# A change to a kernel

A Trainium2 kernel in raw Bass. Each change is traced through the code before it is run; then its result is given, and at the end why.

## The inputs

From the reference program:

~~~python
D_MODEL = 1024
BATCH = 1
SEQ = 256
DEPTH = 2
DEC_BATCH = 8
DEC_SEQ = 4
PAST_LEN = 2048
PAGE_SIZE = 128
N_META = 16
POOL_WINDOWS = (2, 4, 8, 16)
N_POOL_GROUPS = len(POOL_WINDOWS)
POOL_GROUP = D_MODEL // N_POOL_GROUPS
POOL_CTX = max(POOL_WINDOWS) - 1
CONV_WIDTH = 31
CONV_CTX = CONV_WIDTH - 1
D_FF = ((8 * D_MODEL // 3 + 255) // 256) * 256
N_EXPERTS = 8
TOP_K = 2
N_POOL_LAYERS = (DEPTH + 1) // 2
N_CONV_LAYERS = DEPTH // 2
DEEPNORM_ALPHA = float((2 * DEPTH) ** 0.25)
DEEPNORM_BETA = float((8 * DEPTH) ** -0.25)
LN_EPS = 1e-5
kernel_name = "hybrid_pool_conformer_deepnorm_moe_step"
_drawn_inputs = setup_inputs
def setup_inputs(seed: int = 0) -> dict:
    key = jax.random.key(seed)
    ks = jax.random.split(key, 32)
    n = lambda k, shape, s: jax.random.normal(k, shape, jnp.float32) * s
    D, F, E = D_MODEL, D_FF, N_EXPERTS
    NP, NC = N_POOL_LAYERS, N_CONV_LAYERS
    return {
        "x_prompt": n(ks[0], (BATCH, SEQ, D), 1.0),
        "x_sample": n(ks[1], (DEC_BATCH, DEC_SEQ, D), 1.0),
        "state_pool": n(ks[2], (NP, DEC_BATCH, POOL_CTX, D), 1.0),
        "state_conv": n(ks[3], (NC, DEC_BATCH, CONV_CTX, D), 0.5),
        "meta": n(ks[4], (N_META, D), 1.0),
        "pool_w": n(ks[5], (NP, N_POOL_GROUPS, POOL_GROUP, POOL_GROUP), DEEPNORM_BETA * POOL_GROUP ** -0.5),
        "pool_scale": 1.0 + n(ks[6], (NP, D), 0.1),
        "conv_w1": n(ks[7], (NC, D, 2 * D), D ** -0.5),
        "conv_b1": n(ks[8], (NC, 2 * D), 0.02),
        "conv_dw": n(ks[9], (NC, CONV_WIDTH, D), CONV_WIDTH ** -0.5),
        "conv_dw_b": n(ks[10], (NC, D), 0.02),
        "conv_ln_g": 1.0 + n(ks[11], (NC, D), 0.05),
        "conv_ln_b": n(ks[12], (NC, D), 0.02),
        "conv_w2": n(ks[13], (NC, D, D), DEEPNORM_BETA * D ** -0.5),
        "conv_b2": n(ks[14], (NC, D), 0.02),
        "ln_mix_g": 1.0 + n(ks[15], (DEPTH, D), 0.05),
        "ln_mix_b": n(ks[16], (DEPTH, D), 0.02),
        "ln_ffn_g": 1.0 + n(ks[17], (DEPTH, D), 0.05),
        "ln_ffn_b": n(ks[18], (DEPTH, D), 0.02),
        "ffn_w_gate": n(ks[19], (NP, D, F), D ** -0.5),
        "ffn_w_up": n(ks[20], (NP, D, F), D ** -0.5),
        "ffn_w_down": n(ks[21], (NP, F, D), DEEPNORM_BETA * F ** -0.5),
        "moe_router": n(ks[22], (NC, D, E), D ** -0.5),
        "moe_w_gate": n(ks[23], (NC, E, D, F), D ** -0.5),
        "moe_w_up": n(ks[24], (NC, E, D, F), D ** -0.5),
        "moe_w_down": n(ks[25], (NC, E, F, D), DEEPNORM_BETA * F ** -0.5),
    }
def setup_inputs(seed=0):
    import zlib
    import numpy as np
    out = dict(_drawn_inputs(seed))
    spreads = {}
    factors = {'conv_b1': 2.691,
     'conv_dw_b': 3.008,
     'conv_ln_g': 2.682,
     'conv_ln_b': 10.099,
     'conv_b2': 4.054}
    for name, (base, spread) in spreads.items():
        noise = np.random.default_rng([zlib.crc32(name.encode()), seed]).standard_normal(out[name].shape)
        drawn = base * np.exp(spread * noise) if base else spread * noise
        out[name] = __import__('jax').numpy.asarray(drawn.astype(out[name].dtype))
    for name, factor in factors.items():
        out[name] = (out[name] * factor).astype(out[name].dtype)
    return out
~~~

## The kernel

This version passes the check below. Parts that the changes do not touch are left out, as marked.

~~~python
from contextlib import ExitStack
import concourse.bass as bass
from concourse import mybir
F32 = mybir.dt.float32
F32R = mybir.dt.float32r
I32 = mybir.dt.int32
U32 = mybir.dt.uint32
ALU = mybir.AluOpType
ACT = mybir.ActivationFunctionType
AX = mybir.AxisListType
P = 128
RAW = 11
# ... lines 13 to 16 left out
def build_trunk(nc, x_prompt, x_sample, state_pool, state_conv, meta, pool_w, pool_scale, conv_w1,
# ... lines 18 to 21 left out
    D = x_prompt.shape[2]
    KC = D // P
    SEQ = x_prompt.shape[1]
    SB, ST_ = x_sample.shape[:2]
    META = meta.shape[0]
    PCTX = state_pool.shape[2]
    CCTX = state_conv.shape[2]
    TAPS = conv_dw.shape[1]
    F = ffn_w_gate.shape[2]
    E = moe_router.shape[2]
    NPR = META + SEQ
    NS = SB * ST_
    NT = NPR + NS
    NM = SEQ + NS
    ALPHA = float(4) ** 0.25
    HALF = D // 2
    TW = 256
    TR = 2
    NJ = F // TW
    FC = F // P
    IN_ROWS = (P, P, NT - 2 * P)
    OUT_ROWS = (P, P, NM - 2 * P)
# ... lines 44 to 47 left out
    NW2 = D // TW
    T_MOE = T_W2 + NW2
    TE = 3 * NJ
    assert TE % RAW == 0 and TE % SPLIT == 0
    with ExitStack() as ctx:
# ... lines 53 to 69 left out
        ident = const("ident", [P, P])
        mean_mat = const("mean_mat", [P, P])
        ones = const("ones", [P, P])
        before = const("before", [P, P])
        slot_no = const("slot_no", [P, P])
        vec = const("vec", [P, 104 + KC * TAPS])
        eps = const("eps", [P, 1])
        router = const("router", [P, KC, E])
        logits = const("logits", [P, 3, E])
# ... lines 79 to 81 left out
        prob = const("prob", [P, 3, 4])
        pick1 = const("pick1", [P, 3, E])
        pick2 = const("pick2", [P, 3, E])
        taken = const("taken", [P, 3, E])
        gate = const("gate", [P, 3, 1 + E])
        slot_of = const("slot_of", [P, 3, E + 1])
        most = const("most", [P, 1])
        most_i = const("most_i", [P, 1], I32)
# ... lines 90 to 101 left out
        zT = area("zT", [P, KC, NT], F32, 0)
# ... lines 103 to 117 left out
        vrows = at("vrows", [P, 3, P], F32, slot(10))
# ... lines 119 to 124 left out
        UP = CCTX + NPR
        UEXT = UP + SB * (CCTX + ST_)
# ... lines 127 to 142 left out
        acc = area("acc", [P, 3, D], F32, M0 + 24576)
# ... lines 144 to 151 left out
        sel_t = area("sel_t", [P, NM], F32R, M1 + 12288)
        g_row = area("g_row", [P, D], F32, M1 + 13440)
        b_row = area("b_row", [P, D], F32, M1 + 17536)
        yy_hi = area("yy_hi", [P, D], F32R, 0)
        yy_lo = area("yy_lo", [P, D], F32R, 4096)
        sel = area("sel", [P, 3, P], F32R, 8192)
        ps = [ctx.enter_context(nc.psum_tensor(f"bank{i}", [P, 512], F32)) for i in range(8)]
        def sem(name):
            return ctx.enter_context(nc.semaphore(name))
# ... lines 161 to 164 left out
        vec_landed = sem("vec_landed")
        router_landed = sem("router_landed")
# ... lines 167 to 172 left out
        tile_used = sem("tile_used")
        consts_ready = sem("consts_ready")
        ctx_zeroed = sem("ctx_zeroed")
        turned = sem("turned")
        evac_v = sem("evac_v")
        evac_a = sem("evac_a")
# ... lines 179 to 182 left out
        resid_ready = sem("resid_ready")
        scaled = sem("scaled")
        pooled = sem("pooled")
        z_done = sem("z_done")
        mean_done = sem("mean_done")
# ... lines 188 to 192 left out
        y_done = sem("y_done")
        gains_ready = sem("gains_ready")
        xhi_done = sem("xhi_done")
        xlo_done = sem("xlo_done")
# ... lines 197 to 200 left out
        down_done = sem("down_done")
# ... lines 202 to 211 left out
        prod_done = sem("prod_done")
        prod_used = sem("prod_used")
        routed = sem("routed")
        gap_ready = sem("gap_ready")
        exp_done = sem("exp_done")
# ... lines 217 to 222 stand in the diff
        gathered = sem("gathered")
        xg_hi_done = sem("xg_hi_done")
        xg_lo_done = sem("xg_lo_done")
        h_turned = sem("h_turned")
        ht_hi_done = sem("ht_hi_done")
# ... lines 228 to 231 left out
        yy_lo_done = sem("yy_lo_done")
# ... lines 233 to 240 left out
        V_SCALE, V_B1, V_DWB, V_CG, V_CB, V_B2, V_MG, V_MB, V_FG, V_FB, V_DW = (
            0, 8, 24, 32, 40, 48, 56, 72, 88, 96, 104)
        def v(col):
            return vec[:, col:col + 1]
# ... lines 245 to 249 left out
        uext_s = uext[:, :, UP:UEXT].rearrange("p c (j b) -> p c b j", b=SB)
        dw_cols = vec[:, V_DW:V_DW + KC * TAPS].rearrange("p (k c) -> p k c", c=KC)
        norms = [
            (lambda c: zT[:, c, :], NT, V_MG, V_MB),
            (lambda c: zT[:, c, :], NT, V_FG, V_FB),
# ... lines 255 to 263 stand in the diff
        T_CONVJ = N_IN
        T_UJ = T_CONVJ + len(CONV_JOBS)
        T_XJ = T_UJ + len(U_JOBS)
        A_IN = 5
        A_CONV = A_IN + len(CONV_JOBS)
        A_U = A_CONV + len(U_JOBS)
# ... lines 270 to 275 stand in the diff
        ACT_DIAGS = (5, 7)
        def diag_slot(j):
            return (T_W2 + j) % SPLIT
        block = ctx.enter_context(nc.Block())
        @block.sync
        def _(sp):
            def load(t, src, dst):
                if t >= RAW:
                    sp.wait_ge(split_ready, t - RAW + 1)
# ... lines 285 to 290 stand in the diff
            sp.dma_start(poolw[:], pool_w[0].rearrange("g (c p) e -> p g c e", p=P)).then_inc(poolw_landed, 16)
# ... lines 292 to 297 stand in the diff
                for k in range(2):
                    lo = k * D + i * TW
                    load(T_W1 + 2 * i + k, conv_w1[0, :, lo:lo + TW].rearrange("(c p) f -> p c f", p=P), wide)
            sp.wait_ge(jlo_done, NJ)
            for i in range(2):
                sp.dma_start(sconv[0:4 * CCTX, i, :],
# ... lines 304 to 306 left out
            def expert_tile(e, j):
# ... lines 308 to 314 left out
                if kind == 2:
                    src = moe_w_down[0].rearrange("e (j r) f -> (e j) r f", r=TW)[bass.ds(e * NJ + i, 1)]
# ... lines 317 to 319 left out
            def load_expert(n, e, j):
                t = T_MOE + j
                sp.wait_ge(split_ready, n * TE + (t - RAW + 1))
                src, dst = expert_tile(e, j) if j < TE else expert_tile((e + 1) % E, j - TE)
# ... lines 324 to 363 left out
        def _(pool):
# ... lines 365 to 384 left out
            for step in plan:
                j = int(step[1])
                if step[0] == "d":
                    q, k0, k1 = DIAGS[j]
                    if j < SPLIT:
                        pool.wait_ge(tile_used, T_W2 + j - SPLIT + 1)
# ... lines 391 to 393 left out
                    pool.tensor_tensor(out, ident[:].unsqueeze(1).to_broadcast([P, k1 - k0, P]),
                                       dw_lo[:, k0:k1, q - Q0:q - Q0 + 1].to_broadcast([P, k1 - k0, P]),
                                       ALU.mult).then_inc(diag_lo_done, 1)
                else:
                    if j == 0:
                        pool.wait_ge(u_done, KC)
                        pool.wait_ge(tile_used, T_W2)
# ... lines 401 to 406 left out
                    pool.tensor_tensor(prod[:, j % 2].rearrange("p (b t) k -> p b t k", b=SB), windows, taps,
                                       ALU.mult).then_inc(prod_done, 1)
            pool.wait_ge(var_done, 4)
            pool.memset(xn_hi[:, 2, :].bitcast(F32), 0.0).then_inc(ctx_zeroed, 1)
            pool.memset(xn_lo[:, 2, :].bitcast(F32), 0.0).then_inc(ctx_zeroed, 1)
        N_CONSTS = 10
        @block.scalar
        def _(act):
# ... lines 415 to 432 stand in the diff
                    if t >= SPLIT:
                        act.wait_ge(tile_used, t - SPLIT + 1)
                else:
                    act.wait_ge(raw_landed[t % RAW], n * (16 * TE // RAW) + 16 * (t // RAW + 1))
                    act.wait_ge(tile_used, n * TE + (t - SPLIT + 1))
                act.copy(w_hi[t % SPLIT][:], raw[t % RAW][:]).then_inc(hi_ready, 1)
            n_evac = 0
            for job, (i, half) in enumerate(IN_JOBS):
                c0 = half * 4
                src = ps[job % 8][:, :].rearrange("p (c n) -> p c n", c=4)
                if i == "pool":
                    act.wait_ge(turned, job + 1)
# ... lines 445 to 447 left out
                    last.then_inc(evac_a, 1)
                elif half == 1 and i in (0, 1):
                    act.wait_ge(turned, job + 1)
                    act.copy(pext[:, c0:c0 + 4, PCTX + P * i:PCTX + P * (i + 1)], src).then_inc(evac_a, 1)
                elif half == 1 and i == 2:
                    act.wait_ge(turned, job + 1)
# ... lines 454 to 469 left out
            def norm(L, following):
                z, n, g, b = norms[L]
                preload(ACT.Sqrt)
                for c in range(KC):
                    act.wait_ge(xc_done, KC * L + c + 1)
                    act.activation(sq[:, c, 0:n], z(c), ACT.Square).then_inc(sq_done, 1)
                act.wait_ge(var_done, L + 1)
                act.activation(rs[:, 0:n], ps[1][:, 0:n], ACT.Sqrt, bias=eps[:, 0:1]).then_inc(std_done, 1)
                preload(following)
# ... lines 479 to 515 left out
            for k, (i, half) in enumerate(CONV_JOBS):
                act.wait_ge(turned, T_CONVJ + k + 1)
                src = ps[2 + k][:, :].rearrange("p (c n) -> p c n", c=4)
# ... lines 519 to 565 left out
            for k, (part, half) in enumerate(U_JOBS):
                act.wait_ge(turned, T_UJ + k + 1)
                n = (CCTX, NS)[part]
                act.copy(unat[0:n, part, half * HALF:(half + 1) * HALF],
                         ps[U_BANKS[k]][0:n, :]).then_inc(evac_a, 1)
# ... lines 571 to 581 left out
            for c in range(KC):
                act.wait_ge(yg_done, KC * 3 + c + 1)
                act.activation(norms[3][0](c), norms[3][0](c), ACT.Identity,
                               bias=v(norms[3][3] + c)).then_inc(y_done, 1)
            for k, (i, half) in enumerate(X_JOBS):
                n = OUT_ROWS[i]
                act.wait_ge(turned, T_XJ + k + 1)
                if i == 2:
# ... lines 590 to 599 stand in the diff
                    act.wait_ge(gathered, 2 * g + (k + 1))
                    act.copy(xg_hi[:, 4 * k:4 * k + 4, :],
                             ps[1 + 2 * k][:, :].rearrange("p (c n) -> p c n", c=4)).then_inc(xg_hi_done, 1)
            def one_pass(r):
                xg_evac(r * RTOT)
                with act.Fori(0, E) as e:
                    n = r * E + e
                    t0 = n * TE
                    def silu(j, gate_tile):
                        act.wait_ge(tile_used, t0 + (T_MOE + gate_tile + 1))
                        act.wait_ge(h_done, n * NJ + (FC + j))
                        act.activation(sgn[:], ps[j % 2][:, 0:TW], ACT.Silu).then_inc(silu_done, 1)
                    def turn_evac(j):
                        act.wait_ge(h_turned, n * NJ + (j + 1))
# ... lines 614 to 631 left out
                    act.wait_ge(tile_used, t0 + (T_MOE + TE))
                    for k in range(2):
                        act.copy(yy_hi[:, k * HALF:(k + 1) * HALF], ps[6 + k][:, :]).then_inc(yy_hi_done, 1)
            one_pass(0)
            act.wait_ge(flag_ready, 1)
# ... lines 637 to 644 left out
            for i in range(3):
                n = OUT_ROWS[i]
                act.wait_ge(fin_recip, i + 1)
                act.activation(acc[0:n, i, :], acc[0:n, i, :], ACT.Identity, scale=std3[0:n, i:i + 1],
                               bias=shift3[0:n, i:i + 1]).then_inc(fin_norm, 1)
        @block.tensor
        def _(pe):
            pe.wait_ge(consts_ready, N_CONSTS)
# ... lines 653 to 671 stand in the diff
                    for c in range(4):
                        last = pe.transpose(dst[:, c, 0:n], xin[0:n, i, (c0 + c) * P:(c0 + c + 1) * P], ident[0:n, 0:n])
                last.then_inc(turned, 1)
# ... lines 675 to 691 stand in the diff
                        pe.wait_ge(z_done, Z_BEFORE[L] + 1)
# ... lines 693 to 699 stand in the diff
                last.then_inc(var_done, 1)
            def feature_block(banks, n, t, blocks, x_base=None):
                wh, wl = wide(w_hi[t % SPLIT]), wide(w_lo[t % SPLIT])
                for c in range(KC):
                    if x_base is not None:
                        pe.wait_ge(xlo_done, x_base + c + 1)
                    for bank, s in zip(banks, blocks):
                        cols = slice(s * P, (s + 1) * P)
# ... lines 708 to 712 left out
            for i in range(NJ):
                for kind in range(2):
# ... lines 715 to 723 left out
                    last.then_inc(tile_used, 1)
            pe.wait_ge(h_done, FC)
            for i in range(NJ):
# ... lines 727 to 729 left out
                wh, wl = tall(w_hi[t % SPLIT]), tall(w_lo[t % SPLIT])
                for s in range(TR):
                    for c in range(KC):
                        cols = slice(c * P, (c + 1) * P)
                        for k, (w, x) in enumerate(((wh, h_hi), (wh, h_lo), (wl, h_hi))):
# ... lines 735 to 743 stand in the diff
            for k, (i, half) in enumerate(CONV_JOBS):
                n = 4 * CCTX
                for c in range(4):
                    f = 4 * half + c
                    last = pe.transpose(ps[2 + k][:, c * P:c * P + n], sconv[0:n, i, f * P:(f + 1) * P], ident[0:n, 0:n])
                last.then_inc(turned, 1)
            pe.wait_ge(evac_a, A_CONV)
            for i in range(NW1 // 2):
                for kind in range(2):
# ... lines 753 to 761 left out
                    last.then_inc(tile_used, 1)
            pe.wait_ge(u_done, KC)
            for k, (part, half) in enumerate(U_JOBS):
                dst = ps[U_BANKS[k]]
                for c in range(4):
                    f = 4 * half + c
                    src = uext[:, f, UP - CCTX:UP] if part == 0 else uext[:, f, UP + CCTX * SB:UEXT]
                    n = (CCTX, NS)[part]
                    last = pe.transpose(dst[0:n, c * P:(c + 1) * P], src, ident[:])
                last.then_inc(turned, 1)
            for j, (q, k0, k1) in enumerate(DIAGS):
# ... lines 773 to 776 left out
                for k in range(k0, k1):
                    cols = slice((k - k0) * P, (k - k0 + 1) * P)
                    for m, (w, x) in enumerate(((w_hi, uc_hi), (w_hi, uc_lo), (w_lo, uc_hi))):
                        last = pe.matmul(ps[2 + c][:, 0:SEQ], w[diag_slot(j)][:, cols], x[:, c, k:k + SEQ],
                                         start=(k == 0 and m == 0), stop=(k == TAPS - 1 and m == 2))
                last.then_inc(diag_used, 1)
            pe.wait_ge(evac_a, A_U)
            norm(2)
# ... lines 785 to 803 stand in the diff
                    last = pe.transpose(ps[(3 + k) % 8][0:n, c * P:(c + 1) * P],
                                        zT[:, f, META + P * i:META + P * i + n], ident[:])
                last.then_inc(turned, 1)
            pe.wait_ge(mask_ready, 1)
# ... lines 808 to 819 stand in the diff
                    for c in range(4):
                        f = (4 * k + c) * P
                        for m in range(6):
                            x, i = (xn_hi, xn_lo)[m % 2], m // 2
                            last = pe.matmul(ps[1 + 2 * k][:, c * P:(c + 1) * P], x[:, i, f:f + P], sel[:, i, :],
                                             start=(m == 0), stop=(m == 5))
                    last.then_inc(gathered, 1)
            def scatter(y_count):
                pe.wait_ge(yy_lo_done, y_count)
                for k in range(6):
                    i, half = k // 2, k % 2
# ... lines 831 to 835 left out
            def one_pass(r):
                gather(r * RTOT)
                with pe.Fori(0, E) as e:
# ... lines 839 to 855 left out
                    def down(j, t):
# ... lines 857 to 859 left out
                        for s in range(TR):
                            for half in range(2):
                                cols = slice(half * HALF, (half + 1) * HALF)
# ... lines 863 to 911 left out
        def _(dve):
            steps = [0]
            def link(ins):
                steps[0] += 1
                ins.then_inc(dve_step, 1)
                dve.wait_ge(dve_step, steps[0])
            def lo(t, n=None):
                dve.wait_ge(hi_ready, t + 1 if n is None else n * TE + (t + 1))
                dve.tensor_tensor(w_lo[t % SPLIT][:], raw[t % RAW][:], w_hi[t % SPLIT][:],
                                  ALU.subtract).then_inc(split_ready, 1)
            for job, (i, half) in enumerate(IN_JOBS):
                src = ps[job % 8][:, :].rearrange("p (c n) -> p c n", c=4)
                if half == 0 and i in (0, 1):
                    dve.wait_ge(turned, job + 1)
                    dve.tensor_copy(pext[:, 0:4, PCTX + P * i:PCTX + P * (i + 1)], src).then_inc(evac_v, 1)
                elif half == 0 and i == 2:
                    dve.wait_ge(turned, job + 1)
                    dve.tensor_copy(pext[:, 0:4, PCTX + 2 * P:PCTX + NPR], src[:, :, 0:META])
                    for c in range(4):
                        last = dve.tensor_copy(pext_s[:, c, :, PCTX:PCTX + ST_],
                                               src[:, c, META:META + NS].rearrange("p (b j) -> p b j", b=SB))
                    last.then_inc(evac_v, 1)
# ... lines 934 to 945 stand in the diff
                cur, other, have = win_a, win_b, 2
                link(dve.tensor_tensor(cur[:, :, 1:PEXT], x[:, :, 1:PEXT], x[:, :, 0:PEXT - 1], ALU.add))
                while have < w:
                    lo_col = 2 * have - 1
                    link(dve.tensor_tensor(other[:, :, lo_col:PEXT], cur[:, :, lo_col:PEXT],
                                           cur[:, :, lo_col - have:PEXT - have], ALU.add))
# ... lines 952 to 955 left out
                for c in range(2):
                    link(dve.tensor_tensor(out[:, c, 0:w], cur[:, c, PCTX:PCTX + w], recip[:, 0:w], ALU.mult))
                    link(dve.tensor_tensor(out[:, c, 0:w], out[:, c, 0:w], x[:, c, PCTX:PCTX + w], ALU.subtract))
                    cur_s = cur[:, c, PCTX + NPR:PEXT].rearrange("p (b j) -> p b j", b=SB)[:, :, PCTX:PCTX + ST_]
                    last = dve.scalar_tensor_tensor(
# ... lines 961 to 973 stand in the diff
                    lo(T_W2)
                dve.wait_ge(mean_done, L + 1)
                dve.wait_ge(z_done, Z_BEFORE[L] + (KC if L != 2 else 1))
                if L == 2:
# ... lines 978 to 983 stand in the diff
                def low(c):
                    dve.wait_ge(xhi_done, KC * L + c + 1)
                    if L < 2:
                        dve.wait_ge(yg_done, KC * L + c + 1)
                        ins = dve.scalar_tensor_tensor(out=x_lo[:, c, 0:n], in0=z(c), scalar=v(b + c),
                                                       in1=x_hi[:, c, 0:n], op0=ALU.add, op1=ALU.subtract)
                    else:
                        ins = dve.tensor_tensor(x_lo[:, c, 0:n], z(c), x_hi[:, c, 0:n], ALU.subtract)
                    ins.then_inc(xlo_done, 1)
                for c in range(KC):
                    dve.scalar_tensor_tensor(out=z(c), in0=z(c), scalar=v(g + c), in1=rs[:, 0:n],
                                             op0=ALU.mult, op1=ALU.mult).then_inc(yg_done, 1)
                    if L < 3 and c >= 1:
                        low(c - 1)
                if L < 3:
                    low(KC - 1)
            dve.wait_ge(z_done, KC)
            dve.tensor_scalar(vec[:, V_SCALE:V_SCALE + KC], vec[:, V_MB:V_MB + KC], ALPHA, None, ALU.mult)
            dve.scalar_tensor_tensor(out=vec[:, V_B2:V_B2 + KC], in0=vec[:, V_FB:V_FB + KC], scalar=ALPHA,
                                     in1=vec[:, V_B2:V_B2 + KC], op0=ALU.mult, op1=ALU.add).then_inc(gains_ready, 1)
# ... lines 1004 to 1038 left out
            def convolve(pair, count):
                for _ in range(count):
                    for q in (2 * pair, 2 * pair + 1):
                        k = taps_done[q]
                        out, src = cacc[:, q, 0:SEQ], uext[:, q, META + k:META + k + SEQ]
                        if k == 0:
                            ins = dve.tensor_scalar(out, src, v(V_DW + q), v(V_DWB + q), ALU.mult, ALU.add)
                        else:
                            dve.wait_ge(conv_step, len(convolved) - convolved[::-1].index(q))
                            ins = dve.scalar_tensor_tensor(out=out, in0=src, scalar=v(V_DW + KC * k + q), in1=out,
# ... lines 1049 to 1052 left out
            for i in range(NW1 // 2):
# ... lines 1054 to 1060 left out
                for s in range(2):
                    q = 2 * i + s
                    dve.wait_ge(sig_done, q + 1)
                    src = ps[2 * (q % 4)]
# ... lines 1065 to 1071 left out
            for c in range(NPE):
                dve.wait_ge(uc_hi_done, c + 1)
                dve.tensor_tensor(uc_lo[:, c, :], uext[:, Q0 + c, META:META + UW], uc_hi[:, c, :],
                                  ALU.subtract).then_inc(uc_lo_done, 1)
            def sum_windows(c):
                dve.wait_ge(prod_done, c + 1)
                dve.tensor_reduce(cacc[:, c, SEQ:NM], prod[:, c % 2], AX.X, ALU.add).then_inc(prod_used, 1)
# ... lines 1079 to 1083 left out
            dve.tensor_tensor(cacc[:, :, SEQ:NM], cacc[:, :, SEQ:NM],
                              vec[:, V_DWB:V_DWB + KC].unsqueeze(2).to_broadcast([P, KC, NS]), ALU.add).then_inc(z_done, 1)
# ... lines 1086 to 1088 left out
            for i in range(NW2):
                lo(T_W2 + 2 + i)
                dve.wait_ge(tile_used, T_W2 + i + 1)
                for s in range(2):
                    q = 2 * i + s
                    dve.wait_ge(scaled, KC + q + 1)
                    dve.tensor_tensor(zT[:, q, META:NT], zT[:, q, META:NT], ps[q][:, 0:NM], ALU.add).then_inc(z_done, 1)
            norm(3)
# ... lines 1097 to 1103 stand in the diff
            link(last)
            for i in range(3):
                last = dve.max_index(top_i[:, i, :], top_v[:, i, :], logits[:, i, :])
            link(last)
            dve.tensor_tensor(prob[:, :, 0:1], top_v[:, :, 1:2], top_v[:, :, 0:1], ALU.subtract).then_inc(gap_ready, 1)
            link(dve.tensor_copy(top_f[:], top_i[:, :, 0:2]))
            for i in range(3):
                for k, pick in enumerate((pick1, pick2)):
                    last = dve.tensor_scalar(pick[:, i, :], slot_no[:, 0:E], top_f[:, i, k:k + 1], None, ALU.is_equal)
            link(last)
            for i in range(3):
# ... lines 1115 to 1151 stand in the diff
                if i == 2:
                    dve.wait_ge(ctx_zeroed, 4)
# ... lines 1154 to 1159 stand in the diff
                    n = OUT_ROWS[i]
                    cols = slice(half * HALF, (half + 1) * HALF)
                    dve.wait_ge(spread, done + (k + 1))
                    dve.scalar_tensor_tensor(out=acc[0:n, i, cols], in0=ps[SCATTER_BANKS[k]][0:n, :],
                                             scalar=gate[0:n, i, bass.ds(col, 1)], in1=acc[0:n, i, cols],
                                             op0=ALU.mult, op1=ALU.add).then_inc(summed, 1)
            def xg_low(g):
                for k in range(2):
                    dve.wait_ge(xg_hi_done, 2 * g + (k + 1))
                    dve.tensor_tensor(xg_lo[:, 4 * k:4 * k + 4, :],
                                      ps[1 + 2 * k][:, :].rearrange("p (c n) -> p c n", c=4),
                                      xg_hi[:, 4 * k:4 * k + 4, :], ALU.subtract).then_inc(xg_lo_done, 1)
            def one_pass(r):
                xg_low(r * RTOT)
                with dve.Fori(0, E) as e:
                    n = r * E + e
                    def mult(j, up_tile):
                        dve.wait_ge(silu_done, n * NJ + (FC + j + 1))
                        dve.wait_ge(tile_used, n * TE + (T_MOE + up_tile + 1))
                        dve.tensor_tensor(hn[:], sgn[:], ps[2 + j % 2][:, 0:TW], ALU.mult).then_inc(h_done, 1)
                    def turn_low(j):
                        dve.wait_ge(ht_hi_done, n * NJ + (j + 1))
                        dve.tensor_tensor(ht_lo[:], ps[4 + j % 2][:, 0:TR * P].rearrange("p (c n) -> p c n", c=TR),
                                          ht_hi[:], ALU.subtract).then_inc(ht_lo_done, 1)
# ... lines 1184 to 1186 left out
                    dve.wait_ge(h_done, n * NJ + (FC + 1))
                    add_scattered(e, r * SCAT + e * 6, range(4))
                    for j in range(1, NJ):
                        g = 3 * j - 1
                        lo(T_MOE + g + 2, n)
                        if j == 1:
                            add_scattered(e, r * SCAT + e * 6, range(4, 6))
                        turn_low(j - 1)
                        lo(T_MOE + g + 3, n)
                        mult(j, g + 1)
# ... lines 1197 to 1203 stand in the diff
                    for k in range(2):
                        dve.wait_ge(yy_hi_done, n * 2 + (k + 1))
                        cols = slice(k * HALF, (k + 1) * HALF)
                        dve.tensor_tensor(yy_lo[:, cols], ps[6 + k][:, :], yy_hi[:, cols],
                                          ALU.subtract).then_inc(yy_lo_done, 1)
                dve.wait_ge(yy_lo_done, (r * E + E) * 2 + 2)
                add_scattered(E, r * SCAT + 6 * E, range(6))
                dve.wait_ge(summed, r * SCAT + SCAT)
            dve.wait_ge(acc_ready, 6)
            one_pass(0)
            dve.wait_ge(flag_ready, 1)
            largest = dve.value_load(most_i[0:1, 0:1], min_val=0, max_val=NM)
            with dve.If(largest > P):
                with dve.Fori(1, 3) as r:
                    dve.wait_ge(gathered, r * (2 * RTOT))
# ... lines 1219 to 1225 stand in the diff
                for k in range(2):
                    last = dve.bn_stats(stats[0:n, i, k, :], acc[0:n, i, k * HALF:(k + 1) * HALF])
                link(last)
                dve.bn_aggr(mv[0:n, i, :], stats[0:n, i, :, :].rearrange("p a b -> p (a b)")).then_inc(fin_stats, 1)
            for i in range(3):
# ... lines 1231 to 1233 left out
                dve.scalar_tensor_tensor(out=shift3[0:n, i:i + 1], in0=mv[0:n, i, 0:1], scalar=-1.0,
                                         in1=std3[0:n, i:i + 1], op0=ALU.mult, op1=ALU.mult).then_inc(fin_recip, 1)
            dve.wait_ge(rows_landed, 32)
            for i in range(3):
                n = OUT_ROWS[i]
                dve.wait_ge(fin_norm, i + 1)
                dve.tensor_tensor(acc[0:n, i, :], acc[0:n, i, :], g_row[0:n, :], ALU.mult).then_inc(fin_g, 1)
                dve.wait_ge(fin_g, i + 1)
                dve.tensor_tensor(acc[0:n, i, :], acc[0:n, i, :], b_row[0:n, :], ALU.add).then_inc(fin_out, 1)
# ... lines 1243 to 1264 left out
~~~

## The check

Each version is built for the chip and then run in the instruction-level simulator with its race detector on. The run must end, and the outputs must be finite and agree with the reference within bounds. A version can fail by a data race, a semaphore race, a deadlock, NaN or inf, wrong values, a read of memory that it has not written, or a refusal by the build. The simulator fills memory that was never written with NaN and refuses most reads of bytes that still belong to an earlier tile.

## Change 1, to the kernel above

~~~diff
--- before.py
+++ after.py
@@ -217,6 +217,7 @@
         slots_moved = sem("slots_moved")
         mask_ready = sem("mask_ready")
         placed = sem("placed")
+        counted = sem("counted")
         flag_ready = sem("flag_ready")
         acc_ready = sem("acc_ready")
         sel_ready = sem("sel_ready")
@@ -255,9 +256,9 @@
             (lambda c: cacc[:, c, :], NM, V_CG, V_CB),
             (lambda c: zT[:, c, META:NT], NM, V_MG + KC, V_MB + KC),
         ]
-        IN_JOBS = [(i, half) for i in range(3) for half in range(2)] + [("pool", 0), ("pool", 1), ("vec", 0)]
-        VEC_JOB = len(IN_JOBS) - 1
-        N_IN = len(IN_JOBS)
+        IN_JOBS = [(i, half) for i in range(3) for half in range(2)] + [("pool", 0), ("pool", 1)]
+        VEC_BANK = 7
+        N_IN = len(IN_JOBS) + 1
         CONV_JOBS = [(i, half) for i in range(2) for half in range(2)]
         U_JOBS = [(part, half) for part in range(2) for half in range(2)]
         X_JOBS = [(i, half) for i in range(3) for half in range(2)]
@@ -270,6 +271,7 @@
         RTOT = E + 1
         SCAT = 6 * (E + 1)
         SCATTER_BANKS = (1, 4, 5, 3, 6, 7)
+        MEAN_AHEAD = 4
         U_BANKS = (6, 7, 0, 1)
         Z_BEFORE = (0, KC, 2 * KC, 2 * KC + 1)
         DIAGS = [(q, k0, min(k0 + 16, TAPS)) for q in range(Q0, KC) for k0 in (0, 16)]
@@ -285,6 +287,19 @@
                 elif t == FIRST_BORROWED:
                     sp.wait_ge(z_done, KC)
                 sp.dma_start(dst(raw[t % RAW]), src).then_inc(raw_landed[t % RAW], 16)
+            def load_vectors():
+                rows = [(pool_scale[0:1], 1), (conv_b1[0:1], 2), (conv_dw_b[0:1], 1), (conv_ln_g[0:1], 1),
+                        (conv_ln_b[0:1], 1), (conv_b2[0:1], 1), (ln_mix_g, 2), (ln_mix_b, 2),
+                        (ln_ffn_g[0:1], 1), (ln_ffn_b[0:1], 1)]
+                r0 = 0
+                for src, k in rows:
+                    sp.dma_start(vrows[r0:r0 + KC * k, 0, :],
+                                  src.rearrange("a (c p) -> (a c) p", p=P)).then_inc(vec_landed, 16)
+                    r0 += KC * k
+                dw_rows = conv_dw[0].rearrange("k (c p) -> (k c) p", p=P)
+                for i in range(2):
+                    sp.dma_start(vrows[0:124, 1 + i, :], dw_rows[124 * i:124 * i + 124, :]).then_inc(vec_landed, 16)
+                sp.dma_start(router[:], moe_router[0].rearrange("(c p) e -> p c e", p=P)).then_inc(router_landed, 16)
             sp.dma_start(xin[META:P, 0, :], x_prompt[0, 0:P - META, :]).then_inc(x_landed[0], 16)
             sp.dma_start(xin[:, 1, :], x_prompt[0, P - META:2 * P - META, :]).then_inc(x_landed[1], 16)
             sp.dma_start(xin[META:META + NS, 2, :], x_sample.rearrange("b t d -> (b t) d")).then_inc(x_landed[2], 16)
@@ -292,6 +307,8 @@
             for i in range(NJ):
                 for k, w in ((0, ffn_w_gate), (1, ffn_w_up)):
                     load(2 * i + k, w[0, :, i * TW:(i + 1) * TW].rearrange("(c p) f -> p c f", p=P), wide)
+                if i == 0:
+                    load_vectors()
             for i in range(NJ):
                 load(T_DOWN + i, ffn_w_down[0, i * TW:(i + 1) * TW, :].rearrange("(c p) f -> p c f", p=P), tall)
             for i in range(NW1 // 2):
@@ -415,18 +432,6 @@
             act.dma_start(xin[0:META, 0, :], meta).then_inc(x_landed[0], 16)
             act.dma_start(xin[0:META, 2, :], x_prompt[0, 2 * P - META:SEQ, :]).then_inc(x_landed[2], 16)
             act.dma_start(spool[0:SB * PCTX, :], state_pool[0].rearrange("b j d -> (b j) d")).then_inc(spool_landed, 16)
-            rows = [(pool_scale[0:1], 1), (conv_b1[0:1], 2), (conv_dw_b[0:1], 1), (conv_ln_g[0:1], 1),
-                    (conv_ln_b[0:1], 1), (conv_b2[0:1], 1), (ln_mix_g, 2), (ln_mix_b, 2),
-                    (ln_ffn_g[0:1], 1), (ln_ffn_b[0:1], 1)]
-            r0 = 0
-            for src, k in rows:
-                act.dma_start(vrows[r0:r0 + KC * k, 0, :],
-                              src.rearrange("a (c p) -> (a c) p", p=P)).then_inc(vec_landed, 16)
-                r0 += KC * k
-            dw_rows = conv_dw[0].rearrange("k (c p) -> (k c) p", p=P)
-            for i in range(2):
-                act.dma_start(vrows[0:124, 1 + i, :], dw_rows[124 * i:124 * i + 124, :]).then_inc(vec_landed, 16)
-            act.dma_start(router[:], moe_router[0].rearrange("(c p) e -> p c e", p=P)).then_inc(router_landed, 16)
             def hi(t, n=None):
                 if n is None:
                     act.wait_ge(raw_landed[t % RAW], 16 * (t // RAW + 1))
@@ -590,10 +595,13 @@
                     act.wait_ge(ctx_zeroed, 4)
                 cols = slice(half * HALF, (half + 1) * HALF)
                 act.copy(xn_hi[0:n, i, cols], ps[(3 + k) % 8][0:n, :]).then_inc(xhi_done, 1)
-                act.mul(acc[0:n, i, cols], ps[(3 + k) % 8][0:n, :], ALPHA).then_inc(acc_ready, 1)
             act.wait_ge(gap_ready, 1)
             act.activation(prob[:, :, 1:2], prob[:, :, 0:1], ACT.Exp).then_inc(exp_done, 1)
             preload(ACT.Silu)
+            for k, (i, half) in enumerate(X_JOBS):
+                n = OUT_ROWS[i]
+                act.mul(acc[0:n, i, half * HALF:(half + 1) * HALF], ps[(3 + k) % 8][0:n, :],
+                        ALPHA).then_inc(acc_ready, 1)
             act.wait_ge(u_stored, 16 * (1 + ST_))
             def xg_evac(g):
                 for k in range(2):
@@ -653,19 +661,11 @@
             for job, (i, half) in enumerate(IN_JOBS):
                 c0 = half * 4
                 dst = ps[job % 8][:, :].rearrange("p (c n) -> p c n", c=4)
-                if job >= 8:
-                    pe.wait_ge(evac_v, job - 7)
                 if i == "pool":
                     pe.wait_ge(spool_landed, 16)
                     n = SB * PCTX
                     for c in range(4):
                         last = pe.transpose(dst[:, c, 0:n], spool[0:n, (c0 + c) * P:(c0 + c + 1) * P], ident[0:n, 0:n])
-                elif i == "vec":
-                    pe.wait_ge(vec_landed, 16 * 12)
-                    pe.transpose(ps[0][:, 0:104], vrows[0:104, 0, :], ident[0:104, 0:104])
-                    for k in range(2):
-                        last = pe.transpose(ps[0][:, 104 + 124 * k:228 + 124 * k], vrows[0:124, 1 + k, :],
-                                            ident[0:124, 0:124])
                 else:
                     pe.wait_ge(x_landed[i], 16 if i == 1 else 32)
                     n = IN_ROWS[i]
@@ -675,17 +675,23 @@
             pe.wait_ge(poolw_landed, 16)
             pe.wait_ge(evac_a, A_IN)
             for g in range(4):
+                if g == 3:
+                    pe.wait_ge(vec_landed, 16 * 12)
+                    pe.transpose(ps[VEC_BANK][:, 0:104], vrows[0:104, 0, :], ident[0:104, 0:104])
+                    for k in range(2):
+                        last = pe.transpose(ps[VEC_BANK][:, 104 + 124 * k:228 + 124 * k], vrows[0:124, 1 + k, :],
+                                            ident[0:124, 0:124])
+                    last.then_inc(turned, 1)
+                    pe.wait_ge(evac_v, 4)
                 pe.wait_ge(d_ready, g + 1)
                 for e in range(2):
                     for c in range(2):
                         last = pe.matmul(ps[2 * g + e][:, 0:NT], poolw[:, g, c, e * P:(e + 1) * P],
                                          dT[:, 2 * g + c, :], start=(c == 0), stop=(c == 1))
                     last.then_inc(pooled, 1)
-            def norm(L):
+            def mean_part(L, chunks):
                 z, n, g, b = norms[L]
-                if L == 1 or L == 3:
-                    pe.wait_ge(z_done, Z_BEFORE[L] + 2)
-                for c in range(KC):
+                for c in chunks:
                     if L != 2:
                         pe.wait_ge(z_done, Z_BEFORE[L] + c + 1)
                     elif c == 0:
@@ -693,7 +699,13 @@
                     elif c >= Q0:
                         pe.wait_ge(conv_out, c - Q0 + 1)
                     last = pe.matmul(ps[0][:, 0:n], mean_mat[:], z(c), start=(c == 0), stop=(c == KC - 1))
-                last.then_inc(mean_done, 1)
+                    if c == KC - 1:
+                        last.then_inc(mean_done, 1)
+            def norm(L):
+                z, n, g, b = norms[L]
+                mean_part(L, range((0, MEAN_AHEAD, 0, MEAN_AHEAD)[L], KC))
+                if L == 1 or L == 3:
+                    pe.wait_ge(z_done, Z_BEFORE[L] + 2)
                 for c in range(KC):
                     pe.wait_ge(sq_done, KC * L + c + 1)
                     last = pe.matmul(ps[1][:, 0:n], mean_mat[:], sq[:, c, 0:n], start=(c == 0), stop=(c == KC - 1))
@@ -735,9 +747,15 @@
                             last = pe.matmul(ps[c][:, 0:NT], w[:, s, cols], x[i % 2][:, s, :],
                                              start=(i == 0 and s == 0 and k == 0),
                                              stop=(i == NJ - 1 and s == TR - 1 and k == 2))
-                        if i == NJ - 1 and s == TR - 1 and c < KC - 1:
-                            last.then_inc(down_done, 1)
-                last.then_inc(tile_used, 1)
+                        if i == NJ - 1 and s == TR - 1:
+                            if c < KC - 1:
+                                last.then_inc(down_done, 1)
+                            else:
+                                last.then_inc(tile_used, 1)
+                            if c >= KC - MEAN_AHEAD:
+                                mean_part(1, [c - KC + MEAN_AHEAD])
+                if i < NJ - 1:
+                    last.then_inc(tile_used, 1)
             norm(1)
             pe.wait_ge(sconv_landed, 32)
             pe.wait_ge(z_done, 2 * KC)
@@ -785,19 +803,23 @@
             for i in range(NW2):
                 t = T_W2 + i
                 pe.wait_ge(split_ready, t + 1)
+                if i == NW2 - 1:
+                    mean_part(3, range(MEAN_AHEAD))
                 last = feature_block((ps[2 * i], ps[2 * i + 1]), NM, t, (0, 1), 2 * KC if i == 0 else None)
                 last.then_inc(tile_used, 1)
             norm(3)
             pe.wait_ge(router_landed, 16)
-            pe.wait_ge(y_done, 2 * KC)
             pe.wait_ge(z_done, Z_BEFORE[3] + KC)
-            for i in range(3):
-                n = OUT_ROWS[i]
-                for c in range(KC):
-                    last = pe.matmul(ps[2][0:n, i * E:(i + 1) * E], zT[:, c, META + P * i:META + P * i + n],
+            for c in range(KC):
+                pe.wait_ge(y_done, KC + c + 1)
+                for i in range(3):
+                    n = OUT_ROWS[i]
+                    last = pe.matmul(ps[i][0:n, 0:E], zT[:, c, META + P * i:META + P * i + n],
                                      router[:, c, :], start=(c == 0), stop=(c == KC - 1))
             last.then_inc(routed, 1)
             for k, (i, half) in enumerate(X_JOBS):
+                if k == 5:
+                    pe.wait_ge(gap_ready, 1)
                 n = OUT_ROWS[i]
                 for c in range(4):
                     f = 4 * half + c
@@ -808,12 +830,13 @@
             for i in range(3):
                 for k in range(i + 1):
                     n = OUT_ROWS[k]
-                    pe.matmul(ps[1][:, i * E:(i + 1) * E], (before if k == i else ones)[0:n, :], taken[0:n, k, :],
+                    last = pe.matmul(ps[1][:, i * E:(i + 1) * E], (before if k == i else ones)[0:n, :], taken[0:n, k, :],
                               start=(k == 0), stop=(k == i))
+            last.then_inc(placed, 1)
             for k in range(3):
                 n = OUT_ROWS[k]
                 last = pe.matmul(ps[1][:, 3 * E:4 * E], ones[0:n, :], taken[0:n, k, :], start=(k == 0), stop=(k == 2))
-            last.then_inc(placed, 1)
+            last.then_inc(counted, 1)
             def gather(g):
                 pe.wait_ge(sel_ready, g + 1)
                 for k in range(2):
@@ -934,12 +957,21 @@
             dve.wait_ge(consts_ready, N_CONSTS)
             link(dve.tensor_scalar(recip[:], slot_no[:, 0:16], 1.0, None, ALU.add))
             link(dve.reciprocal(recip[:], recip[:]))
-            dve.wait_ge(turned, VEC_JOB + 1)
-            dve.tensor_copy(vec[:], ps[0][:, 0:104 + KC * TAPS]).then_inc(evac_v, 1)
-            dve.wait_ge(evac_v, 4)
-            dve.wait_ge(evac_a, A_IN)
+            def residual(chunks):
+                for c in chunks:
+                    dve.wait_ge(pooled, c + 1)
+                    dve.scalar_tensor_tensor(out=zT[:, c, :], in0=ps[c][:, 0:NT], scalar=v(V_SCALE + c),
+                                             in1=zT[:, c, :], op0=ALU.mult, op1=ALU.add).then_inc(z_done, 1)
+            dve.wait_ge(evac_v, 3)
             dve.wait_ge(ctx_zeroed, 1)
             for g, w in enumerate(WINDOWS):
+                dve.wait_ge(evac_a, A_IN - 1 if g < 2 else A_IN)
+                if g == 3:
+                    dve.wait_ge(turned, N_IN)
+                    dve.tensor_copy(vec[:], ps[VEC_BANK][:, 0:104 + KC * TAPS]).then_inc(evac_v, 1)
+                    dve.wait_ge(evac_v, 4)
+                    dve.wait_ge(resid_ready, 1)
+                    residual(range(4))
                 x = pext[:, 2 * g:2 * g + 2, :]
                 if g:
                     dve.wait_ge(d_ready, g)
@@ -961,13 +993,9 @@
                         out=out[:, c, NPR:NT].rearrange("p (b j) -> p b j", b=SB), in0=cur_s, scalar=1.0 / w,
                         in1=pext_s[:, 2 * g + c, :, PCTX:PCTX + ST_], op0=ALU.mult, op1=ALU.subtract)
                 last.then_inc(d_ready, 1)
-            dve.wait_ge(resid_ready, 1)
-            for c in range(KC):
-                dve.wait_ge(pooled, c + 1)
-                dve.scalar_tensor_tensor(out=zT[:, c, :], in0=ps[c][:, 0:NT], scalar=v(V_SCALE + c), in1=zT[:, c, :],
-                                         op0=ALU.mult, op1=ALU.add).then_inc(z_done, 1)
+            residual((4, 5))
             lo(0)
-            lo(1)
+            residual((6, 7))
             def norm(L):
                 z, n, g, b = norms[L]
                 if L == 2:
@@ -978,6 +1006,8 @@
                     dve.wait_ge(conv_out, NPE)
                 for c in range(KC):
                     dve.tensor_tensor(z(c), z(c), ps[0][:, 0:n], ALU.subtract).then_inc(xc_done, 1)
+                if L == 0:
+                    lo(1)
                 dve.wait_ge(std_done, L + 1)
                 dve.wait_ge(xc_done, KC * (L + 1))
                 link(dve.reciprocal(rs[:, 0:n], rs[:, 0:n]))
@@ -1097,7 +1127,7 @@
             dve.wait_ge(routed, 1)
             for i in range(3):
                 n = OUT_ROWS[i]
-                last = dve.tensor_copy(logits[0:n, i, :], ps[2][0:n, i * E:(i + 1) * E])
+                last = dve.tensor_copy(logits[0:n, i, :], ps[i][0:n, 0:E])
             link(last)
             for i in range(3):
                 last = dve.max(top_v[:, i, :], logits[:, i, :])
@@ -1115,37 +1145,6 @@
                 n = OUT_ROWS[i]
                 last = dve.tensor_tensor(taken[0:n, i, :], pick1[0:n, i, :], pick2[0:n, i, :], ALU.add)
             last.then_inc(mask_ready, 1)
-            dve.wait_ge(exp_done, 1)
-            link(dve.tensor_scalar(prob[:, :, 2:3], prob[:, :, 1:2], 1.0, None, ALU.add))
-            link(dve.reciprocal(prob[:, :, 2:3], prob[:, :, 2:3]))
-            link(dve.tensor_tensor(prob[:, :, 3:4], prob[:, :, 1:2], prob[:, :, 2:3], ALU.mult))
-            for i in range(3):
-                last = dve.tensor_scalar(pick1[:, i, :], pick1[:, i, :], prob[:, i, 2:3], None, ALU.mult)
-            link(last)
-            for i in range(3):
-                n = OUT_ROWS[i]
-                last = dve.scalar_tensor_tensor(out=gate[0:n, i, 1:1 + E], in0=pick2[0:n, i, :],
-                                                scalar=prob[0:n, i, 3:4], in1=pick1[0:n, i, :],
-                                                op0=ALU.mult, op1=ALU.add)
-            link(last)
-            dve.wait_ge(placed, 1)
-            dve.wait_ge(mask_ready, 1)
-            for i in range(3):
-                last = dve.scalar_tensor_tensor(out=slot_of[:, i, 0:E], in0=ps[1][:, i * E:(i + 1) * E], scalar=1.0,
-                                                in1=taken[:, i, :], op0=ALU.add, op1=ALU.mult)
-            link(last)
-            link(dve.tensor_scalar(slot_of[:, :, 0:E], slot_of[:, :, 0:E], 1.0, None, ALU.subtract))
-            link(dve.tensor_reduce(most[:], ps[1][:, 3 * E:4 * E], AX.X, ALU.max))
-            dve.tensor_copy(most_i[:], most[:]).then_inc(flag_ready, 1)
-            def select(e, count):
-                for i in range(3):
-                    last = dve.tensor_scalar(sel[:, i, :], slot_no[:], slot_of[:, i, bass.ds(e, 1)], None, ALU.is_equal)
-                last.then_inc(sel_ready, 1)
-            dve.wait_ge(turned, T_XJ + len(X_JOBS))
-            select(0, 0)
-            dve.memset(sel_t[:].bitcast(F32), 0.0)
-            dve.memset(yy_hi[:].bitcast(F32), 0.0).then_inc(yy_lo_done, 1)
-            dve.memset(yy_lo[:].bitcast(F32), 0.0).then_inc(yy_lo_done, 1)
             for k, (i, half) in enumerate(X_JOBS):
                 n = OUT_ROWS[i]
                 dve.wait_ge(xhi_done, 3 * KC + k + 1)
@@ -1154,6 +1153,38 @@
                 cols = slice(half * HALF, (half + 1) * HALF)
                 dve.tensor_tensor(xn_lo[0:n, i, cols], ps[(3 + k) % 8][0:n, :], xn_hi[0:n, i, cols],
                                   ALU.subtract).then_inc(xlo_done, 1)
+            dve.wait_ge(placed, 1)
+            dve.wait_ge(mask_ready, 1)
+            for i in range(3):
+                last = dve.scalar_tensor_tensor(out=slot_of[:, i, 0:E], in0=ps[1][:, i * E:(i + 1) * E], scalar=1.0,
+                                                in1=taken[:, i, :], op0=ALU.add, op1=ALU.mult)
+            link(last)
+            link(dve.tensor_scalar(slot_of[:, :, 0:E], slot_of[:, :, 0:E], 1.0, None, ALU.subtract))
+            def select(e):
+                for i in range(3):
+                    last = dve.tensor_scalar(sel[:, i, :], slot_no[:], slot_of[:, i, bass.ds(e, 1)], None, ALU.is_equal)
+                last.then_inc(sel_ready, 1)
+            dve.wait_ge(turned, T_XJ + len(X_JOBS))
+            select(0)
+            dve.wait_ge(exp_done, 1)
+            link(dve.tensor_scalar(prob[:, :, 2:3], prob[:, :, 1:2], 1.0, None, ALU.add))
+            link(dve.reciprocal(prob[:, :, 2:3], prob[:, :, 2:3]))
+            link(dve.tensor_tensor(prob[:, :, 3:4], prob[:, :, 1:2], prob[:, :, 2:3], ALU.mult))
+            for i in range(3):
+                last = dve.tensor_scalar(pick1[:, i, :], pick1[:, i, :], prob[:, i, 2:3], None, ALU.mult)
+            link(last)
+            for i in range(3):
+                n = OUT_ROWS[i]
+                last = dve.scalar_tensor_tensor(out=gate[0:n, i, 1:1 + E], in0=pick2[0:n, i, :],
+                                                scalar=prob[0:n, i, 3:4], in1=pick1[0:n, i, :],
+                                                op0=ALU.mult, op1=ALU.add)
+            link(last)
+            dve.wait_ge(counted, 1)
+            link(dve.tensor_reduce(most[:], ps[1][:, 3 * E:4 * E], AX.X, ALU.max))
+            dve.tensor_copy(most_i[:], most[:]).then_inc(flag_ready, 1)
+            dve.memset(sel_t[:].bitcast(F32), 0.0)
+            dve.memset(yy_hi[:].bitcast(F32), 0.0).then_inc(yy_lo_done, 1)
+            dve.memset(yy_lo[:].bitcast(F32), 0.0).then_inc(yy_lo_done, 1)
             def add_scattered(col, done, halves):
                 for k in halves:
                     i, half = k // 2, k % 2
@@ -1197,7 +1228,7 @@
                         lo(T_MOE + g + 4, n)
                         if j == 2:
                             dve.wait_ge(sel_turned, n + 1)
-                            select(e + 1, 0)
+                            select(e + 1)
                     turn_low(NJ - 1)
                     xg_low(r * RTOT + e + 1)
                     lo(T_MOE + TE + 1, n)
@@ -1219,7 +1250,7 @@
                     dve.tensor_scalar(slot_of[:, :, 0:E], slot_of[:, :, 0:E], float(P), None,
                                       ALU.subtract).then_inc(slots_moved, 1)
                     dve.wait_ge(slots_moved, r)
-                    select(0, 0)
+                    select(0)
                     one_pass(r)
             for i in range(3):
                 n = OUT_ROWS[i]
~~~

### Trace

1. The hunks, in order.
- New semaphore `counted`.
- `IN_JOBS` loses "vec"; `VEC_BANK = 7`; `N_IN` stays 9.
- `MEAN_AHEAD = 4`.
- SP issues the vector and router DMAs after tiles 0 and 1; ACT loses them.
- ACT's `acc` multiplies move behind `Exp` and the Silu preload.
- PE: vector transposes move to g == 3, bank 7; the mean is split into `mean_part`.
- PE down loop: `mean_part(1, ...)` inside the last tile, `tile_used` re-attached. Last W2 tile: `mean_part(3, range(4))`.
- Router: banks 0, 1, 2 with c outermost; X job 5 waits `gap_ready`.
- `placed` moves before the count matmuls, which now raise `counted`.
- DVE: `residual` in pieces, `lo(1)` inside norm(0), logits from `ps[i]`, the routing tail reordered, `select` loses an argument.

2. Does the vector load on SP block? `load_vectors()` follows tiles 0 and 1. `vrows` lies at `slot(10)`, and a borrowed slot waits `sp.wait_ge(z_done, KC)`, which comes after the vec copy. That holds if FIRST_BORROWED is at least 2; its value is in lines left out. The count is 10 row DMAs + 2 = 12, matching `16 * 12`.

3. Bank 7 for the vectors. Job 7 is pool half 1, evacuated by ACT, and PE waits `evac_a` 5 before the g loop. At g == 3 PE transposes into bank 7, raising `turned` to 9 = N_IN. DVE waits 9, copies, and raises `evac_v` to 4; PE waits 4 before `d_ready` 4 and before writing banks 6 and 7. DVE does not need PE's g == 3 matmuls at that point: `residual(range(4))` needs `pooled` 4, from g = 0 and 1. No cycle.

4. Is `A_IN - 1` enough for g < 2? ACT evacuates (0,1), (1,1), (2,1), pool 0, pool 1. Value 4 means pool half 0 is done, since ACT's queue is strict FIFO. Groups 0 and 1 read chunks 0–3, which are half 0; DVE's own half-0 copies are covered by `evac_v` 3. Groups 2 and 3 wait 5. Closed.

5. `z_done` still counts 1 to 8 in chunk order: 0–3, then 4, 5, then 6, 7. `lo(0)` still precedes `lo(1)`, so `split_ready` keeps its order. ACT's `hi(1)` could not depend on norm(0) earlier, because `lo(1)` then stood ahead of it.

6. Mean ahead in the down loop. In the last tile with s = 1, c = 4 runs chunk 0, c = 5 chunk 1, c = 7 chunk 3. Chunk 0 waits `z_done` 9, which DVE raises after adding bank 0; PE raised `down_done` for c = 0 to 3 already. Bank 0's down group closed at c = 0, and c = 4 to 7 write banks 4–7. A `start=True` into bank 0 clears only bank 0's bits, by the Trainium skill's PSUM page. `tile_used` rises once per tile: at c = 7 on the last, otherwise after the loop. Norm(1) continues at c = 4 with no start, and nothing else wrote bank 0. Closed.

7. Mean ahead for L = 3. Z_BEFORE is 17, so chunks 0–3 need `z_done` 18 to 21. DVE reaches q = 3 after `tile_used` T_W2 + 2 and `lo(T_W2 + 3)`, both earlier than PE's i = 3 work. The last feature block writes banks 6 and 7. ACT's `scaled` order is partly left out; no printed line makes a cycle.

8. Router. With c outermost, three groups are open at once, each in its own bank, so their starts do not disturb each other. `y_done` KC + 1 follows norm(3)'s reads of banks 0 and 1. X job 5 uses bank (3 + 5) % 8 = 0, whose logits DVE reads; `gap_ready` comes after the linked copy. Bank 1 logits are read before `mask_ready`, for which PE waits before rewriting bank 1. Closed.

9. Late `acc` multiplies. ACT reads banks 3, 4, 5, 6, 7, 0 after `Exp`. Gather writes banks 1 and 3 after `sel_ready`. DVE's `select(0)` waits `turned`, not `acc_ready`. Could gather's k = 1 write meet ACT's k = 0 read of bank 3? Formerly that multiply preceded later `xhi_done` steps. The PE lines before `one_pass(0)` are left out and may hold a wait on `acc_ready`. This place stays open and is not counted as certain.

10. `placed` and `counted`. PE issues six matmuls into `ps[1][:, 0:3E]`, and the last raises `placed`. It goes straight on to three matmuls into `ps[1][:, 3 * E:4 * E]`, and the last raises `counted`. E = 8, so the columns are 0–23 and 24–31 of the same 2 KiB bank 1, all 128 partitions.

11. DVE does `dve.wait_ge(placed, 1)`, then three `scalar_tensor_tensor` reads of `ps[1][:, i * E:(i + 1) * E]`. `dve.wait_ge(counted, 1)` stands much later, before `tensor_reduce`. Is anything between them enough? `mask_ready` is DVE's own earlier increment. `turned` T_XJ + 6 precedes the count matmuls on PE. The `xhi_done` waits come from ACT and depend only on the transposes. So no semaphore carries the completion of the count matmuls to DVE before the slot reads.

12. Is the column split a defence? The bytes are disjoint and the bits are harmless, since groups 0–2 are finished when the count's start clears them. The Trainium skill's PSUM page states the hazard per bank × quadrant, not per address: a TensorE write and a VectorE read in one bank at once raise PSUM_COLLISION, also at disjoint columns, and the rule is to guard by bank. Formerly `placed` came after the count matmuls, which kept this order.

13. In likely timing DVE is busy with six `xn_lo` subtractions paced by ACT, so the three small matmuls probably finish first. That is timing, not an ordering.

14. The rest of the tail. `slot_of` is ready before `select(0)`; `exp_done`, `gate` and `flag_ready` keep their producers; `taken` is complete before `pick1` is scaled; the memsets of `yy_hi` and `yy_lo` over zT follow `turned`. Both `select` call forms were updated.

15. Weighing. Deadlock and wrong values find no support. The printed fault is PE writing bank 1 while DVE may read bank 1, ordered by nothing; the bank 3 question is a second possible case of the same class. The forecast is a PSUM bank conflict reported as a data race, with doubt over whether the detector judges by bytes or the schedule happens to separate the two accesses.

Verdict before the run: it fails with a data race (chance of passing: 36 in 100).

### Result

The version failed with a data race.

~~~text
PsumBankConflict: PSUM bank conflict (core 0): Activation READ(bank3) and the earlier DVE READ(bank3) both use PSUM bank 3, partitions 0-31, and nothing orders them: the earlier instruction is DVE instruction #422 and engine Activation is only synchronized with DVE instructions through #411.
Prior Instruction I-8163 : DVE TensorTensor wait:S[xhi_done]>=25 out=[dt.float32r@xn_lo_119_set:[[3072, 128], [1, 512]]] in=[dt.float32@bank3_set:[[512, 128], [1, 512]], dt.float32r@xn_hi_118_set:[[3072, 128], [1, 512]]] op=AluOpType.subtract  update:S[xlo_done]++1
Current Instruction I-1550 : ACT Activation out=[dt.float32@acc_120_set:[[3072, 128], [1, 512]]] in=[dt.float32@bank3_set:[[512, 128], [1, 512]], 0, 1.4142135623730951, 0] func=ActivationFunctionType.Identity  update:S[acc_ready]++1
~~~

## Trying a fix

The message names two reads of bank 3: DVE's #422, the `xn_lo` subtraction for k = 0 (its wait is `xhi_done` 25 = 3 * KC + 1), and ACT's `acc` multiply, ordered with DVE only through #411. Before the change `exp_done` put DVE's reads after the multiplies. Moving them behind `Exp` and the subtractions ahead of the `exp_done` wait removed that. ACT must wait for `xlo_done` 3 * KC + k + 1 before multiply k. PE also needs `acc_ready` 6 before gather overwrites bank 3, and scatter banks 4 to 7. Bank 1 has the same slip twice: count matmuls beside DVE's slot reads, and gather beside `tensor_reduce`, which now follows `select(0)`. Bank 2 is idle then, so moving the counts there cures both and keeps `placed` early.

~~~diff
--- before.py
+++ after.py
@@ -601,4 +601,5 @@
             for k, (i, half) in enumerate(X_JOBS):
                 n = OUT_ROWS[i]
+                act.wait_ge(xlo_done, 3 * KC + k + 1)
                 act.mul(acc[0:n, i, half * HALF:(half + 1) * HALF], ps[(3 + k) % 8][0:n, :],
                         ALPHA).then_inc(acc_ready, 1)
@@ -836,6 +837,7 @@
             for k in range(3):
                 n = OUT_ROWS[k]
-                last = pe.matmul(ps[1][:, 3 * E:4 * E], ones[0:n, :], taken[0:n, k, :], start=(k == 0), stop=(k == 2))
+                last = pe.matmul(ps[2][:, 0:E], ones[0:n, :], taken[0:n, k, :], start=(k == 0), stop=(k == 2))
             last.then_inc(counted, 1)
+            pe.wait_ge(acc_ready, 6)
             def gather(g):
                 pe.wait_ge(sel_ready, g + 1)
@@ -1181,5 +1183,5 @@
             link(last)
             dve.wait_ge(counted, 1)
-            link(dve.tensor_reduce(most[:], ps[1][:, 3 * E:4 * E], AX.X, ALU.max))
+            link(dve.tensor_reduce(most[:], ps[2][:, 0:E], AX.X, ALU.max))
             dve.tensor_copy(most_i[:], most[:]).then_inc(flag_ready, 1)
             dve.memset(sel_t[:].bitcast(F32), 0.0)
~~~

Each multiply now follows DVE's read of its bank, and PE's later writes follow all six. DVE raises `xlo_done` 25 to 30 without waiting for `acc_ready`, so no cycle appears. Bank 2's logits are read before `mask_ready`, and its next writer, the first up tile, likely waits for `xg_lo_done`, which DVE raises after the reduction. The left-out expert lines and the order of the `sel_t` memset are the remaining risk; passing is likely. Chance of passing: 80 in 100.

The patched version passed the check.

The message names the k = 0 read pair, and the pass with an ACT wait on that read in place bears it out; no run tested the bank 2 move or PE's `acc_ready` wait alone, and the patched version was not run on a chip. The per-chunk ACT waits cure it. PE's wait is not shown necessary: "PE also needs `acc_ready` 6" guesses at left-out lines, and the first gather touches only banks 1 and 3.

## Why change 1 failed

The deciding rule is the one that the Trainium skill's PSUM page gives: two engines may not touch one bank and quadrant at once, reads against reads included. The lines were protected before by each multiply standing ahead of `Exp` on ACT, and the subtract loop behind the `exp_done` wait on DVE.

On trn2 that page measured ScalarE read with VectorE read raising PSUM_COLLISION and mostly wrong data, so on a chip the run would be expected to end in that error, with mostly wrong data read, whenever the two overlap (not run).

The trace in hindsight. The outcome was reached by a wrong cause: steps 10 to 12 decided on PE and DVE in bank 1, while the message names ACT and DVE in bank 3.

Step 9 listed the right ACT reads but asked only "Could gather's k = 1 write meet ACT's k = 0 read"; it never set DVE's moved subtract beside them, and leaned on left-out PE lines.

Step 15, "The printed fault is PE writing bank 1": the bank 3 read pair was printed too.

Step 11, xhi_done waits "depend only on the transposes": `act.wait_ge(ctx_zeroed, 4)` stands there too; its conclusion holds.

The bank 1 hazard looks real by the PSUM page, though not run to a report. The patched version lacks it: the count goes to `ps[2][:, 0:E]`. Step 9's gather doubt is not settled by the message.

To carry over. When a change moves a PSUM access on one engine past a semaphore increment, or another engine's access to the same bank and quadrant ahead of its wait on that semaphore, check whether any wait still orders the pair, whether they read or write, reads against reads included.
